# A change to a kernel

A Trainium2 kernel in Tile. Each change is traced through the code before it is run; then its result is given, and at the end why.

## The inputs

From the reference program:

~~~python
D_MODEL = 1024
BATCH = 1
SEQ = 512
DEPTH = 2
MLSTM_HEADS = 4
MLSTM_DH = 64
MLSTM_CHUNK = 64
CONV_K = 4
HGRN_HEADS = 4
HGRN_DK = 64
HGRN_DV = 64
HGRN_CHUNK = 32
SWA_Q_HEADS = 8
SWA_KV_HEADS = 2
SWA_DH = 64
WINDOW = 128
ROPE_THETA = 500000.0
ROT_DIM = SWA_DH // 4
D_FF = 4 * D_MODEL
PLE_DIM = 256
EPS = 1e-6
MLSTM_W = MLSTM_HEADS * MLSTM_DH
HGRN_KW = HGRN_HEADS * HGRN_DK
HGRN_VW = HGRN_HEADS * HGRN_DV
SWA_QW = SWA_Q_HEADS * SWA_DH
SWA_KVW = SWA_KV_HEADS * SWA_DH
MIX_W = MLSTM_W + HGRN_VW + SWA_QW
IN_SPLITS = (MLSTM_W, MLSTM_W, MLSTM_W, MLSTM_W, MLSTM_HEADS, MLSTM_HEADS,
             HGRN_KW, HGRN_KW, HGRN_VW, HGRN_VW, SWA_QW, SWA_KVW, SWA_KVW)
IN_W = 4 * MLSTM_W + 2 * MLSTM_HEADS + 2 * HGRN_KW + 2 * HGRN_VW + SWA_QW + 2 * SWA_KVW
HEAD_DIM = 64
MIX_WIDTH = D_MODEL
A_HEADS = 4
DIFF_QK_DIM = HEAD_DIM // 2
DIFF_V_DIM = HEAD_DIM
B_HEADS = 6
C_HEADS = 6
DILATED_PATTERNS = ((128, 1), (512, 4), (2048, 16))
Q_BLOCK = 128
D_FF_2 = 2816
def setup_inputs(seed=0):
    out = dict(first_inputs(seed))
    for name, value in second_inputs(seed + 1).items():
        if name != "x":
            out[name + "_2"] = value
    return out
def setup_inputs(seed=0):
    import zlib
    import numpy as np
    out = dict(_drawn_inputs(seed))
    spreads = {}
    factors = {'mlstm_conv_b': 6.907,
     'mlstm_norm_g': 3.499,
     'hgrn_lb_logits': 8.0,
     'hgrn_norm_g': 3.157,
     'swa_q_norm_g': 8.0,
     'swa_k_norm_g': 8.0,
     'swa_sinks': 5.84,
     'ple_norm_g': 7.245,
     'ple_post_norm_g': 2.716,
     'b_mod_2': 4.057,
     'g_attn_2': 8.0,
     'diff_lambda_2': 8.0,
     'subln_g_2': 36.64,
     'forget_bias_2': 30.765,
     'g_mlp_2': 8.0,
     'conv_b_2': 8.0,
     'g_final_2': 8.308}
    for name, (base, spread) in spreads.items():
        noise = np.random.default_rng([zlib.crc32(name.encode()), seed]).standard_normal(out[name].shape)
        drawn = base * np.exp(spread * noise) if base else spread * noise
        out[name] = jnp.asarray(drawn.astype(out[name].dtype))
    for name, factor in factors.items():
        out[name] = (out[name] * factor).astype(out[name].dtype)
    return out
~~~

## The kernel

This version passes the check below. Parts that the changes do not touch are left out, as marked.

~~~python
import math
from contextlib import ExitStack, contextmanager
import numpy as np
import concourse.bass as bass
import concourse.tile as tile
from concourse import mybir
F32 = mybir.dt.float32
F32R = mybir.dt.float32r
BF16 = mybir.dt.bfloat16
I32 = mybir.dt.int32
AF = mybir.ActivationFunctionType
ALU = mybir.AluOpType
# ... lines 13 to 15 left out
P = 128
S = 512
NT = S // P
D = 1024
NF = D // P
DEPTH = 2
EPS = 1e-6
SUB_EPS = 1e-5
BIG = -1.0e30
HSLOT = 1056
FULL = (slice(0, S),)
HALVES = (slice(0, S // 2), slice(S // 2, S))
# ... lines 28 to 35 left out
NF2 = DFF2 // P
CH2 = (6, 6, 5, 5)
def _rows(ap, shape):
    return ap.broadcast_to(shape)
class Builder:
    def __init__(self, ctx, tc, d, out, cfg=None):
        self.tc, self.nc, self.d, self.out = tc, tc.nc, d, out
        self.cfg = cfg or {}
        nc = self.nc
        pool = lambda n, **k: ctx.enter_context(tc.tile_pool(name=n, bufs=1, **k))
        self.cp, self.gp, self.wp = pool("cp"), pool("gp"), pool("wp")
        self.pp, self.dp = pool("pp", space=PSUM), pool("dp", space=DRAM)
        cp = self.cp
        self.sets = ("A", "B")
        self.nmm, self.banks = 0, ("mm",)
        self.x = []
        for i in range(NF):
            t = cp.tile([P, S], F32, name=f"x{i}")
            nc.sync.dma_start(t, d["xT"][:, i * S:(i + 1) * S])
            self.x.append(t)
        self.ident = cp.tile([P, P], F32, name="ident")
        nc.gpsimd.dma_start(self.ident, d["c_ident"])
# ... lines 58 to 63 stand in the diff
        return self.gp.tile([P, S], dt, name="slot" + which, tag=which, bufs=16)
    @contextmanager
    def wide(self):
        self.banks = ("mm", "S", "T")
        yield
        self.banks = ("mm",)
    def mm(self):
        self.nmm += 1
        return self.ps(self.banks[self.nmm % len(self.banks)])
    def tmp(self, pool):
        return pool.tile([P, S], F32, name="tmp", tag="tmp", bufs=4)
    def ps(self, tag, shape=(P, S), name=None):
        bufs = {'mm': 3, 'S': 2, 'T': 2, 'o': 1}[tag]
        return self.pp.tile(list(shape), F32, name=name or "ps_" + tag, tag="ps_" + tag, bufs=bufs)
    def rsqrt(self, pool, out, src, scale, eps, n, name, part=P):
        nc = self.nc
        v = pool.tile([P, n], F32, name=name + "_v", tag="rs_v%d" % n, bufs=2)[:part]
        t = pool.tile([P, n], F32, name=name + "_t", tag="rs_t%d" % n, bufs=2)[:part]
        nc.vector.tensor_scalar(v, src, scale, eps, ALU.mult, ALU.add)
        oi = out.bitcast(I32)
        nc.vector.tensor_scalar(oi, v.bitcast(I32), 1, None, ALU.arith_shift_right)
        nc.vector.tensor_scalar(oi, oi, -1, 0x5F3759DF, ALU.mult, ALU.add)
        for _ in range(3):
            nc.vector.tensor_tensor(t, out, out, ALU.mult)
            nc.vector.scalar_tensor_tensor(t, t, -0.5, v, ALU.mult, ALU.mult)
            nc.vector.scalar_tensor_tensor(out, t, 1.5, out, ALU.add, ALU.mult)
    def split(self, hi, lo, src, eng=None):
# ... lines 91 to 108 stand in the diff
        for i, (ah, al, bh, bl) in enumerate(prs):
            nc.tensor.matmul(out, ah, bh, start=i == 0, stop=False)
            nc.tensor.matmul(out, ah, bl, start=False, stop=False)
            nc.tensor.matmul(out, al, bh, start=False, stop=i == n - 1)
# ... lines 113 to 164 stand in the diff
        if bc:
# ... lines 166 to 182 stand in the diff
        nc = self.nc
        pos = pool.tile([P, NT], I32, name="pos")
        nc.gpsimd.dma_start(pos, self.d["posT"])
# ... lines 186 to 216 left out
        r3 = r.rearrange("p (t f) -> p t f", f=8)
        c3_ = rc.rearrange("p (t f) -> p t f", f=8)
        nc.scalar.activation(self.cc[:, :, 0:8], c3_, AF.Sin)
# ... lines 220 to 242 stand in the diff
            nc.gpsimd.dma_start(t, self.d["row1"][l, off:off + n].partition_broadcast(P))
            return t
        def tok_sink(off, n, dst):
            b = bias(off, n)
            return lambda t, pt: nc.vector.scalar_tensor_tensor(dst(t), pt, rt[:, t:t + 1], b, ALU.mult, ALU.add)
        yf = {}
        def feat_sink(base):
            def sink(m, pt, sl):
                j = base + m
                if j < 4:
                    t = self.slot(Y)
                    y = t
                else:
                    t = mp.tile([P, S + 4], F32, name=f"yf{j}")
                    y = t[:, 4:S + 4]
                nc.vector.tensor_tensor(y, pt, R, ALU.mult)
                nc.scalar.activation(y, y, AF.Identity, bias=fv[:, j:j + 1])
                yf[j] = t
            return sink
        def feat(g):
            self.feat_group(self.wload("w_f1", l * 4 + g, 8 * 256), 8, 2, act, feat_sink(2 * g))
        ysw = [mp.tile([P, 768], F32, name=f"ysw{t}") for t in range(NT)]
        for g in range(3):
            w = self.wload("w_t1", l * 3 + g, 8 * 256)
# ... lines 267 to 294 left out
        sp = ctx.enter_context(self.pool(f"ml{l}"))
        ml = self.mlstm(l, mp, sp, yf, yv, yg, fv, fb)
        next(ml)
        for _ in range(9):
            next(hg)
        for _ in range(4):
            next(ml)
        gh = row[:, 0:512]
        nc.vector.tensor_scalar(gh, gh, 0.5, None, ALU.mult)
        for name, off, dst, silu in (("w_hg1", O_HG, gg, True), ("w_mo1", O_MO, gm, False)):
            w = self.wload(name, l, 8 * 256)
            b = bias(off, 256)
            def gate_sink(t, pt, b=b, dst=dst, silu=silu):
                z = dst[t]
                nc.vector.scalar_tensor_tensor(z, pt, rt[:, t:t + 1], b, ALU.mult, ALU.add)
                th = self.tmp(mp)[:, 0:256]
                nc.scalar.activation(th, z, AF.Tanh, scale=0.5)
                if silu:
                    nc.vector.scalar_tensor_tensor(th, th, 1.0, z, ALU.add, ALU.mult)
                    nc.vector.tensor_tensor(z, th, gh[:, 256:512], ALU.mult)
                else:
                    nc.vector.scalar_tensor_tensor(z, th, 1.0, gh[:, 0:256], ALU.add, ALU.mult)
            self.tok_group(w, 8, 256, act, gate_sink)
        sub = lambda y, i: [y[t][:, i * P:i * P + P] for t in range(NT)]
        sink = lambda m, pt, sl: nc.vector.tensor_tensor(self.x[m][:, sl], self.x[m][:, sl], pt, ALU.add)
        act = [self.to_feat(X, sub(ysw, i), "S") for i in range(4)]
        for g in range(2):
            self.feat_group(self.wload("w_oa1", l * 2 + g, 4 * 512), 4, 4, act, sink, 4 * g)
        for _ in hg:
            pass
        self.hgrn_out(gg)
        act = [self.to_feat(X, sub(gg, i)) for i in range(2)]
        self.feat_group(self.wload("w_oh1", l, 2 * 1024), 2, 8, act, sink)
# ... lines 328 to 334 stand in the diff
        for t in range(NT):
            nc.tensor.transpose(pt[:, t * P:t * P + P], src[t], self.ident)
        h, lo = self.slot(which, F32R), self.slot(which, F32R)
        self.split(h, lo, pt)
        return h, lo
    def swa(self, l, mp, sp, ysw, row):
# ... lines 341 to 347 left out
        for t in range(NT):
            for a, b in ((0, 8), (8, 10)):
                sq = self.tmp(mp)[:, 0:(b - a) * 64]
                nc.scalar.activation(sq, ysw[t][:, a * 64:b * 64], AF.Square)
                nc.vector.tensor_reduce(ssq[:, t * 10 + a:t * 10 + b], sq.rearrange("p (h e) -> p h e", e=64),
                                        AX.X, ALU.add)
        rr = sp.tile([P, NT * 10], F32, name="sw_r")
        self.rsqrt(sp, rr, ssq, 1.0 / 64, EPS, NT * 10, "sw")
# ... lines 356 to 380 left out
        for t in range(NT):
            k0 = max(0, t - 1) * P
            w = (t + 1) * P - k0
            tt = slice(t * P, t * P + P)
# ... lines 385 to 392 left out
                pt = self.ps("S")[:, :w]
# ... lines 394 to 419 left out
    def hgrn(self, l, mp, yf, yhi):
        nc = self.nc
        X, Y = self.sets
        sp = mp
# ... lines 424 to 439 left out
        tmp = lambda: self.tmp(mp)
# ... lines 441 to 443 left out
        for i in range(2):
# ... lines 445 to 463 left out
            th = tmp()
# ... lines 465 to 468 left out
            ee = sp.tile([P, NT], F32, name=f"hg_ee{i}")
# ... lines 470 to 481 left out
            kt = sp.tile([P, 3 * P], F32, name=f"hg_kt{i}")
            nc.scalar.copy(kt, pt[:, 0:3 * P])
            q_.append(q); k_.append(k); G_.append(G); qG.append(qg); kt_.append(kt); eE.append(ee)
        st = [[None] + [sp.tile([P, P], F32, name=f"hg_st{i}{c}") for c in range(3)] for i in range(2)]
# ... lines 486 to 499 left out
        A = [self.slot(Y) for h in range(4)]
# ... lines 501 to 506 left out
        for lev in range(8):
            h = 64 >> lev
            ops = []
            for i in range(2):
                if lev < 7:
# ... lines 512 to 515 left out
                    if h > 1:
                        mid = g4[:, :, 0, h - 1:h].broadcast_to([P, ns, h])
# ... lines 518 to 532 left out
                pt = self.ps("S")
# ... lines 534 to 573 left out
        for u in range(2):
            sq = tmp()
# ... lines 576 to 587 left out
    def mlstm(self, l, mp, sp, yf, yv, yg, fv, fb):
        nc = self.nc
        X, Y = self.sets
        pi, pf = self.ps("T"), self.ps("T")
        for t in range(NT):
            tt = slice(t * P, t * P + P)
# ... lines 594 to 599 left out
        B, nm = f, e
# ... lines 601 to 604 left out
        nc.scalar.activation(e, e, AF.Ln, bias=one)
# ... lines 606 to 611 left out
        md = self.dp.tile([1, 4 * S], F32, name=f"ml_md{l}")
        nc.gpsimd.dma_start(md.rearrange("o (h s) -> (o h) s", h=4), M)
        pc = self.ps("T")
        for t in range(NT):
            tt = slice(t * P, t * P + P)
# ... lines 617 to 622 left out
        cw, cb = fv[:, 8:24], fv[:, 24:28]
# ... lines 624 to 629 left out
        qk = {}
        for i in (0, 2, 1, 3):
# ... lines 632 to 638 left out
            th = sp.tile([P, S], F32, name="ml_W", tag="ml_W", bufs=2)
# ... lines 640 to 647 left out
        for h in range(4):
# ... lines 649 to 656 left out
            for j in range(NT):
                w = S - j * P
                js = slice(j * P, j * P + P)
# ... lines 660 to 664 left out
                if j < NT - 1:
                    nc.scalar.activation(W[:, P:w], Mb[:, j * P + P:S], AF.Exp, bias=aj, scale=-1.0)
                Pj = sp.tile([P, w], F32, name=f"ml_P{j}", tag=f"ml_P{j}", bufs=1)
                nc.vector.tensor_tensor(Pj, pt, W, ALU.mult)
                Ps.append(Pj)
            po = self.ps("T")
# ... lines 671 to 674 left out
            nc.scalar.copy(nS[:, :, h, :], po[:, 0:264].rearrange("p (t e) -> p t e", e=66))
            yield
    def mlstm_out(self, mp, sp, gm):
# ... lines 678 to 685 left out
        for u in range(2):
            sq = self.tmp(mp).rearrange("p (a e) -> p a e", e=64)
            nc.scalar.activation(sq, num[:, u * 8:u * 8 + 8, 0:64], AF.Square)
            nc.vector.tensor_reduce(ssq[:, u * 8:u * 8 + 8], sq, AX.X, ALU.add)
# ... lines 690 to 692 left out
        self.rsqrt(sp, rs, ssq, 1.0 / 64, EPS, 16, "ml")
        nc.vector.tensor_tensor(rs, rs, r, ALU.mult)
        for t in range(NT):
            for h in range(4):
# ... lines 697 to 710 stand in the diff
            def sink(m, pt, sl):
# ... lines 712 to 719 stand in the diff
                self.feat_group(self.wload("w_up1", l * 16 + c * 2 + g, 8 * 256), 8, 2, act, sink)
            acts[c] = out
# ... lines 722 to 738 stand in the diff
            self.mod_part(l, fp, (c - 1) * 6, c * 6)
            down(c - 1)
        pe = []
# ... lines 742 to 771 stand in the diff
        th = pool.tile([P, D], F32, name="sc_th", tag="wm", bufs=2)
        nc.scalar.activation(th, self.sc, AF.Tanh, scale=0.5)
        nc.vector.scalar_tensor_tensor(self.sc, th, 1.0, self.sc, ALU.add, ALU.mult)
        nc.vector.tensor_scalar(self.sc, self.sc, 0.5, None, ALU.mult)
    def mod_part(self, l, pool, j0, j1):
        nc = self.nc
        for j in range(j0, j1):
            w = pool.tile([P, D], F32, name="wm", tag="wm", bufs=2)
            nc.sync.dma_start(w, self.d["w_mod"][l][:, j * D:j * D + D])
            nc.vector.tensor_tensor_reduce(w, w, self.sc, 1.0, 0.0, ALU.mult, ALU.add, accum_out=self.mod[l][:, j:j + 1])
    def block2_consts(self, pool):
        nc = self.nc
        lv = lambda n, w: self.load_vec(pool, n, None, [P, w], n)
        self.c_caus = lv("c_caus", S)
        self.c_dil = lv("c_dil", S)
        self.ra = lv("c_ropea", NT * 64)
        self.rb = lv("c_ropeb", NT * 128)
        self.identb = pool.tile([P, P], BF16, name="identb")
# ... lines 790 to 822 stand in the diff
        a = mp.tile([P, 256], F32, name="rp_a", tag="rp_a", bufs=6)[:, :w]
        b = mp.tile([P, 256], F32, name="rp_b", tag="rp_b", bufs=2)[:, :w]
        hv = lambda ap: ap.rearrange("p (h e) -> p h e", e=2 * half)
        base = t * 4 * half
        bc = lambda lo, hi: tab[:, base + lo:base + hi].unsqueeze(1).broadcast_to([P, nh, hi - lo])
        p3, a3, b3 = hv(pt), hv(a), hv(b)
        nc.vector.tensor_tensor(a3, p3, bc(0, 2 * half), ALU.mult)
        nc.vector.tensor_tensor(b3[:, :, 0:half], p3[:, :, half:], bc(2 * half, 3 * half), ALU.mult)
        nc.vector.tensor_tensor(b3[:, :, half:], p3[:, :, 0:half], bc(3 * half, 4 * half), ALU.mult)
        nc.gpsimd.tensor_tensor(a, a, b, ALU.add)
        return a
    def rope_proj(self, mp, w, act, tab, half, dst):
        nc = self.nc
        a = {}
        def sink(t, pt):
            a[t] = self.rope_group(mp, pt, t, tab, half, 128 // half)
        self.tok_group(w, 8, 256, act, sink)
        for f in range(2):
            tp = self.ps("mm")
            for t in range(NT):
                nc.tensor.transpose(tp[:, t * P:t * P + P], a[t][:, f * P:f * P + P], self.ident)
            nc.scalar.copy(dst[f], tp)
    def softmax_block(self, mp, q, k, t, in1, scale, tri=False, row=None):
        nc = self.nc
        w = (t + 1) * P
        pt = self.ps("S")[:, :w]
        nc.tensor.matmul(pt, q[:, t * P:w], k[:, 0:w], start=True, stop=not tri,
                         tile_position=None if row is None else (row, 0))
# ... lines 851 to 853 left out
        st = mp.tile([P, 2], F32, name="at_st", tag="at_st", bufs=8)
        nc.vector.tensor_tensor_reduce(s, pt, in1, 1.0, -3.0e38, ALU.add, ALU.max, accum_out=st[:, 0:1])
        nc.vector.tensor_scalar(st[:, 0:1], st[:, 0:1], -scale, None, ALU.mult)
        nc.scalar.activation(s, s, AF.Exp, bias=st[:, 0:1], scale=scale, accum_out=st[:, 1:2])
        return s, st[:, 1:2]
    def pv(self, mp, s, t, po, v):
        nc = self.nc
        w = (t + 1) * P
        tp = self.ps("T")
        for c in range(t + 1):
            nc.tensor.transpose(tp[:, c * P:c * P + P], s[:, c * P:c * P + P], self.ident)
        pT = mp.tile([P, S], F32, name="at_pT", tag="at_pT", bufs=3)[:, :w]
# ... lines 866 to 884 stand in the diff
            self.tok_group(w, 8, cn, act, lambda t, pt: nc.scalar.copy(yc[t][:, c0:c0 + cn], pt))
        pf = self.ps("o")
        for t in range(NT):
            nc.tensor.transpose(pf[0:6, t * P:t * P + P], yc[t][:, 384:390], self.ident)
# ... lines 889 to 895 left out
        nc.scalar.activation(e, e, AF.Ln, bias=one)
        nc.vector.scalar_tensor_tensor(f, f, 0.0, e, ALU.min, ALU.subtract)
        nc.vector.tensor_tensor_scan(f, self.ones[0:6, 0:1].broadcast_to([6, S]), f, 0.0, ALU.mult, ALU.add)
# ... lines 899 to 901 left out
        for t in reversed(range(NT)):
            po = self.ps("o")
            den = mp.tile([P, 6], F32, name="at_den", tag="at_den", bufs=2)
            for h in range(6):
# ... lines 906 to 909 left out
                s, dn = self.softmax_block(mp, qk[h // 2][b:b + 64], qk[3 + h // 2][b:b + 64], t, fbt[:, :w], 0.125, True)
# ... lines 911 to 953 left out
        def attend(t):
            po = self.ps("o")
            den = mp.tile([P, 4], F32, name="df_den", tag="df_den", bufs=2)
            for h in range(4):
                m0 = 2 * h
                b0, b1 = (m0 % 4) * 32, (m0 % 4) * 32 + 32
                qt, kt = qka[m0 // 4], qka[2 + m0 // 4]
# ... lines 961 to 971 left out
            sq = self.tmp(mp)[:, 0:256].rearrange("p (h e) -> p h e", e=64)
            nc.scalar.activation(sq, o3, AF.Square)
            ssq = mp.tile([P, 4], F32, name="df_ssq", tag="df_ssq", bufs=2)
            nc.vector.tensor_reduce(ssq, sq, AX.X, ALU.add)
            r = mp.tile([P, 4], F32, name="df_r", tag="df_r", bufs=2)
            self.rsqrt(mp, r, ssq, 1.0 / 64, SUB_EPS, 4, "df")
# ... lines 978 to 980 left out
        yo = [self.slot(X)[:, 0:256] for t in range(NT)]
        wo = None
        def sink(m, pt, sl):
            nc.vector.scalar_tensor_tensor(self.x[m][:, sl], pt, mod[:, 16 + m:17 + m], self.x[m][:, sl],
                                           ALU.mult, ALU.add)
        for sl in HALVES:
            ts = range(sl.start // P, sl.stop // P)
            for t in ts:
                attend(t)
            if wo is None:
                for g in range(4):
                    self.feat_group(self.wload("w_oa2", l * 4 + g, 6 * 256), 6, 2, act, sink, 2 * g)
                wo = self.wload("w_ob2", l, 2 * 1024)
                aa = [(self.slot(Y, F32R), self.slot(Y, F32R)) for _ in range(2)]
            for i in range(2):
                pt = self.ps("T")[:, 0:S // 2]
                for u, t in enumerate(ts):
# ... lines 998 to 1059 stand in the diff
def build(tc, d, out, cfg=None):
# ... lines 1061 to 1086 stand in the diff
    for c in widths:
        g = w[:, o:o + c].reshape(K // P, P, c).transpose(1, 0, 2)
        if kind == "f":
            g = g.reshape(P, K // P, c // P, P).transpose(0, 2, 1, 3)
        out.append(g.reshape(P, -1))
# ... lines 1092 to 1096 left out
def pack(inp):
    a = {k: np.asarray(v) for k, v in inp.items()}
    f = {}
    f["xT"] = a["x"][0].T.reshape(NF, P, S).transpose(1, 0, 2).reshape(P, -1)
    f["pT"] = a["p"][:, 0].transpose(0, 2, 1).reshape(DEPTH, 2, P, S).transpose(0, 2, 1, 3).reshape(DEPTH, P, -1)
    f["posT"] = a["positions"][0].reshape(NT, P).T
    f["vec1"] = np.stack([np.concatenate([_feat(a[n][l]) for n in
                                          ("in_norm_g", "mlp_norm_g", "ple_norm_g", "ple_post_norm_g")], 1)
                          for l in range(DEPTH)])
    off = np.cumsum([0, 256, 256, 256, 256, 4, 4, 256, 256, 256, 256, 512, 128, 128])
    cols = {n: np.arange(off[i], off[i + 1]) for i, n in
            enumerate(("mq", "mk", "mv", "mo", "mi", "mf", "hq", "hf", "hi", "hg", "sq", "sk", "sv"))}
    perm = np.concatenate([np.arange(h * 64, h * 64 + 64) for h in SWA_ORDER])
    cols["sq"] = cols["sq"][perm]
    tok = np.concatenate([cols[n] for n in ("sq", "sk", "sv", "mv", "mi", "mf", "hi", "mo", "hg")])
    feat = np.concatenate([cols[n] for n in ("hf", "hq", "mq", "mk")])
    w_t, w_mv, w_hi, w_mo, w_hg, w_f, w_oa, w_oh, w_ob, w_up, w_dn, w_pp, w_pg = ([] for _ in range(13))
    row, rowg, fe = [], [], []
    for l in range(DEPTH):
# ... lines 1116 to 1130 left out
        cw = a["mlstm_conv_w"][l].reshape(4, 4, P).transpose(2, 1, 0).reshape(P, 16)
# ... lines 1132 to 1145 left out
    n2 = {n: [] for n in ("w_c2", "w_va2", "w_vb2", "w_b2", "w_bv2", "w_a2", "w_av2", "w_oa2", "w_ob2", "w_up2", "w_dn2_6",
                          "w_dn2_5", "row2", "conv2")}
    for l in range(DEPTH):
# ... lines 1149 to 1157 left out
        wo = a["w_out_2"][l]
# ... lines 1159 to 1209 left out
~~~

## The check

Each version is built for the chip and then run in the instruction-level simulator with its race detector on. The run must end, and the outputs must be finite and agree with the reference within bounds. A version can fail by a data race, a semaphore race, a deadlock, NaN or inf, wrong values, a read of memory that it has not written, or a refusal by the build. The simulator fills memory that was never written with NaN and refuses most reads of bytes that still belong to an earlier tile. Tile gives a tile its slot at its first write; tiles of one tag take their slots in the order in which the code first writes them, while other ready work may be reordered; a deadlock over slots is found when the kernel is built. The race detector takes semaphore waits and drains, with what follows from them, as order. Queue order serves between TensorE's matmuls and transposes, except in the row-tile case below; on another engine it does not order a compute instruction's write after an earlier compute instruction's read, whatever the distance. It also counts as data races, when nothing orders them, two engines on one PSUM bank and 32-partition quadrant, reads included; two matmuls from different row tiles of one tiling mode into one bank and quadrant; and two Pool instructions in which different Q7 cores both read or both write the same 16 partitions, the cores being counted from each operand's start partition. A wait on an engine's compute instruction covers its earlier compute instructions. Most reads of SBUF or PSUM bytes last written under another tensor's name are refused, padding included.

## Change 1, to the kernel above

~~~diff
--- before.py
+++ after.py
@@ -58,6 +58,8 @@
         self.ones = cp.tile([P, P], F32, name="ones")
         nc.vector.memset(self.ones, 1.0)
         self.mod = [cp.tile([P, 48], F32, name=f"mod{l}") for l in range(DEPTH)]
+        self.v1 = [self.load_vec(cp, "vec1", l, [P, 32], f"vec1_{l}", eng=nc.scalar) for l in range(DEPTH)]
+        self.v2 = [self.load_vec(cp, "vec2", l, [P, 64], f"vec2_{l}") for l in range(DEPTH)]
     def pool(self, name):
         return self.tc.tile_pool(name=name, bufs=1, reuse_waits="tile")
     def slot(self, which, dt=F32):
@@ -91,18 +93,31 @@
         nc = self.nc
         nc.scalar.copy(hi, src)
         nc.vector.tensor_tensor(lo, src, hi.bitcast(F32), ALU.subtract)
-    def wload(self, name, idx, n):
+    def wload(self, name, idx, n, pool=None):
         nc, wp = self.nc, self.wp
-        hs = []
+        hs, step = [], n // 2
         with self.tc.high_priority():
             for j in range(2):
-                raw = wp.tile([P, HSLOT], F32, name="wr", tag="wr", bufs=3)[:, :n // 2]
-                nc.sync.dma_start(raw, self.d[name][idx][:, j * n // 2:(j + 1) * n // 2])
-                hi = wp.tile([P, HSLOT], F32R, name="wh", tag="wh", bufs=4)[:, :n // 2]
-                lo = wp.tile([P, HSLOT], F32R, name="wl", tag="wl", bufs=4)[:, :n // 2]
-                self.split(hi, lo, raw)
-                hs.append((hi, lo))
-        return hs
+                raw = wp.tile([P, HSLOT], F32, name="wr", tag="wr", bufs=3)[:, :step]
+                nc.sync.dma_start(raw, self.d[name][idx][:, j * step:(j + 1) * step])
+                if pool is None:
+                    hi = wp.tile([P, HSLOT], F32R, name="wh", tag="wh", bufs=4)[:, :step]
+                    lo = wp.tile([P, HSLOT], F32R, name="wl", tag="wl", bufs=4)[:, :step]
+                    self.split(hi, lo, raw)
+                    hs.append((hi, lo))
+                    continue
+                for o in range(0, step, S):
+                    c = min(S, step - o)
+                    hi, lo = self.mtile(pool)
+                    self.split(hi[:, :c], lo[:, :c], raw[:, o:o + c])
+                    hs.append((hi, lo))
+        if pool is None:
+            return lambda o, c: tuple(t[:, o % step:o % step + c] for t in hs[o // step])
+        per = -(-step // S)
+        return lambda o, c: tuple(t[:, o % step % S:o % step % S + c] for t in hs[o // step * per + o % step // S])
+    def mtile(self, pool):
+        return (pool.tile([P, S], F32R, name="m_h", tag="m_h", bufs=self.nm),
+                pool.tile([P, S], F32R, name="m_l", tag="m_l", bufs=self.nm))
     def mm3(self, out, prs):
         nc = self.nc
         n = len(prs)
@@ -113,52 +128,47 @@
     def feat_group(self, w, kt, ng, act, sink, m0=0, parts=FULL):
         for sl in parts:
             for m in range(ng):
-                wh, wl = w[m // (ng // 2)]
-                o = (m % (ng // 2)) * kt * P
                 pt = self.mm()[:, :sl.stop - sl.start]
-                self.mm3(pt, [(wh[:, o + k * P:o + k * P + P], wl[:, o + k * P:o + k * P + P],
-                               act[k][0][:, sl], act[k][1][:, sl]) for k in range(kt)])
+                self.mm3(pt, [w((m * kt + k) * P, P) + (act[k][0][:, sl], act[k][1][:, sl]) for k in range(kt)])
                 sink(m0 + m, pt, sl)
     def tok_group(self, w, kt, c, act, sink):
         for t in range(NT):
             pt = self.mm()[:, :c]
             tt = slice(t * P, t * P + P)
-            prs = []
-            for k in range(kt):
-                wh, wl = w[k // (kt // 2)]
-                o = (k % (kt // 2)) * c
-                prs.append((act[k][0][:, tt], act[k][1][:, tt], wh[:, o:o + c], wl[:, o:o + c]))
-            self.mm3(pt, prs)
+            self.mm3(pt, [(act[k][0][:, tt], act[k][1][:, tt]) + w(k * c, c) for k in range(kt)])
             sink(t, pt)
-    def norm_stats(self, pool, xs, n, eps, name, parts=FULL, tag="n_R"):
-        nc = self.nc
-        acc = pool.tile([P, S], F32, name=name + "_acc", tag="n_acc", bufs=1)
-        R = pool.tile([P, S], F32, name=name + "_R", tag=tag, bufs=1)
-        rt = pool.tile([P, NT], F32, name=name + "_rt", tag="n_rt", bufs=2)
+    def norm_stats(self, pool, xs, n, eps, sl, R, rt):
+        nc = self.nc
+        acc = pool.tile([P, S], F32, name="n_acc", tag="n_acc", bufs=1)
+        ts = range(sl.start // P, sl.stop // P)
+        w = sl.stop - sl.start
+        for i, x in enumerate(xs):
+            if i == 0:
+                nc.scalar.activation(acc[:, sl], x[:, sl], AF.Square)
+                continue
+            sq = self.tmp(pool)
+            nc.scalar.activation(sq[:, sl], x[:, sl], AF.Square)
+            if i < len(xs) - 1:
+                nc.vector.tensor_tensor(acc[:, sl], sq[:, sl], acc[:, sl], ALU.add)
+        pt = self.ps("o")
+        for t in ts:
+            tt = slice(t * P, t * P + P)
+            nc.tensor.matmul(pt[:, t:t + 1], acc[:, tt], self.ones[:, 0:1], start=True, stop=False)
+            nc.tensor.matmul(pt[:, t:t + 1], sq[:, tt], self.ones[:, 0:1], start=False, stop=True)
+        rv = rt[:, ts[0]:ts[-1] + 1]
+        self.rsqrt(pool, rv, pt[:, ts[0]:ts[-1] + 1], 1.0 / n, eps, len(ts), "n")
+        dg = self.tmp(pool)
+        for t in ts:
+            nc.vector.tensor_scalar(dg[:, t * P:t * P + P], self.ident, rt[:, t:t + 1], None, ALU.mult)
+        pr = self.ps("o")
+        nc.tensor.matmul(pr[:, :w], self.ones, dg[:, sl], start=True, stop=True)
+        nc.scalar.copy(R[:, sl], pr[:, :w])
+    def norm_R(self, pool, xs, tag="n_R", parts=FULL):
+        R = pool.tile([P, S], F32, name=tag, tag=tag, bufs=1)
+        rt = pool.tile([P, NT], F32, name="n_rt", tag="n_rt", bufs=2)
         for sl in parts:
-            ts = range(sl.start // P, sl.stop // P)
-            w = sl.stop - sl.start
-            for i, x in enumerate(xs):
-                if i == 0:
-                    nc.scalar.activation(acc[:, sl], x[:, sl], AF.Square)
-                    continue
-                sq = self.tmp(pool)
-                nc.scalar.activation(sq[:, sl], x[:, sl], AF.Square)
-                if i < len(xs) - 1:
-                    nc.vector.tensor_tensor(acc[:, sl], sq[:, sl], acc[:, sl], ALU.add)
-            pt = self.ps("o")
-            for t in ts:
-                tt = slice(t * P, t * P + P)
-                nc.tensor.matmul(pt[:, t:t + 1], acc[:, tt], self.ones[:, 0:1], start=True, stop=False)
-                nc.tensor.matmul(pt[:, t:t + 1], sq[:, tt], self.ones[:, 0:1], start=False, stop=True)
-            self.rsqrt(pool, rt[:, ts[0]:ts[-1] + 1], pt[:, ts[0]:ts[-1] + 1], 1.0 / n, eps, len(ts), name)
-            dg = self.tmp(pool)
-            for t in ts:
-                nc.vector.tensor_scalar(dg[:, t * P:t * P + P], self.ident, rt[:, t:t + 1], None, ALU.mult)
-            pr = self.ps("o")
-            nc.tensor.matmul(pr[:, :w], self.ones, dg[:, sl], start=True, stop=True)
-            nc.scalar.copy(R[:, sl], pr[:, :w])
-        return R, rt
+            self.norm_stats(pool, xs, D, EPS, sl, R, rt)
+        return R
     def load_vec(self, pool, name, idx, shape, tag, bufs=1, dt=F32, bc=None, eng=None):
         t = pool.tile(shape, dt, name=tag, tag=tag, bufs=bufs)
         src = self.d[name] if idx is None else self.d[name][idx]
@@ -166,17 +176,45 @@
             src = src.partition_broadcast(bc)
         (eng or self.nc.gpsimd).dma_start(t, src)
         return t
-    def hsplit(self, which, g):
-        nc = self.nc
-        act = []
+    def hsplit(self, act, g, sl):
+        nc = self.nc
         for i in range(NF):
-            h, l = self.slot(which, F32R), self.slot(which, F32R)
-            nc.scalar.activation(h, self.x[i], AF.Copy, scale=g[:, i:i + 1])
-            nc.vector.scalar_tensor_tensor(l, self.x[i], g[:, i:i + 1], h.bitcast(F32), ALU.mult, ALU.subtract)
-            act.append((h, l))
-        return act
+            h, l = act[i][0][:, sl], act[i][1][:, sl]
+            nc.scalar.activation(h, self.x[i][:, sl], AF.Copy, scale=g[:, i:i + 1])
+            nc.vector.scalar_tensor_tensor(l, self.x[i][:, sl], g[:, i:i + 1], h.bitcast(F32), ALU.mult, ALU.subtract)
+    def pairs(self, sets):
+        return [(self.slot(w, F32R), self.slot(w, F32R)) for w in sets]
+    def pre_scaled(self, g, sets, R=None, rt=None):
+        st = {}
+        def half(pool, sl, all_=False):
+            if not st:
+                st["act"] = self.pairs(sets)
+                st["R"] = R if R is not None else pool.tile([P, S], F32, name="n_R", tag="n_R", bufs=1)
+                st["rt"] = rt if rt is not None else pool.tile([P, NT], F32, name="n_rt", tag="n_rt", bufs=2)
+            self.hsplit(st["act"], g, sl)
+            self.norm_stats(pool, self.x, D, EPS, sl, st["R"], st["rt"])
+        half.st = st
+        return half
+    def pre_normed(self, g, shift, sets):
+        st, nc = {}, self.nc
+        def half(pool, sl):
+            if not st:
+                st["act"] = self.pairs(sets)
+            R = pool.tile([P, S], F32, name="n_R", tag="n_R", bufs=1)
+            rt = pool.tile([P, NT], F32, name="n_rt", tag="n_rt", bufs=2)
+            self.norm_stats(pool, self.x, D, EPS, sl, R, rt)
+            for i in range(NF):
+                h, l = st["act"][i][0][:, sl], st["act"][i][1][:, sl]
+                t = self.tmp(pool)[:, sl]
+                nc.vector.scalar_tensor_tensor(t, self.x[i][:, sl], g[:, i:i + 1], R[:, sl], ALU.mult, ALU.mult)
+                nc.scalar.activation(h, t, AF.Identity, bias=shift[:, i:i + 1])
+                nc.vector.scalar_tensor_tensor(l, t, shift[:, i:i + 1], h.bitcast(F32), ALU.add, ALU.subtract)
+        half.st = st
+        return half
     def block1_consts(self, pool):
         nc, d = self.nc, self.d
+        self.R1 = pool.tile([P, S], F32, name="R1")
+        self.rt1 = pool.tile([P, NT], F32, name="rt1")
         self.c_swam = self.load_vec(pool, "c_swam", None, [P, 256], "c_swam")
         self.c_lvl = self.load_vec(pool, "c_lvl", None, [P, 7 * 64], "c_lvl", dt=I32)
     def rope1(self, pool):
@@ -220,23 +258,32 @@
         nc.scalar.activation(self.ss[:, :, 8:16], r3, AF.Sin)
         nc.vector.tensor_copy(self.cc[:, :, 8:16], self.cc[:, :, 0:8])
         nc.vector.tensor_scalar(self.ss[:, :, 0:8], self.ss[:, :, 8:16], -1.0, None, ALU.mult)
-    def block1_layer(self, l):
+    def pre_in1(self, l):
+        X, _ = self.sets if l == 0 else self.sets[::-1]
+        return self.pre_scaled(self.v1[l][:, 0:8], (X,) * NF, self.R1, self.rt1)
+    def block1_layer(self, l, nxt):
+        if l == 0:
+            pre = self.pre_in1(0)
+            with self.pool("st") as sp:
+                for sl in FULL:
+                    pre(sp, sl)
+        else:
+            pre = self.pre1
+        _, Y = self.sets
         with self.pool(f"b1m{l}") as mp:
-            self.mixers1(l, mp)
+            mid = self.pre_scaled(self.v1[l][:, 8:16], (Y,) * NF, self.R1, self.rt1)
+            self.mixers1(l, mp, pre.st["act"], mid)
         if self.cfg.get("stop") == ("mix1", l):
             return
-        with self.pool(f"b1f{l}") as fp:
-            with self.wide():
-                self.mlp1(l, fp)
+        with self.pool(f"b1f{l}") as fp, self.wide():
+            self.mlp1(l, fp, mid.st["act"], nxt)
         self.sets = self.sets[::-1]
-    def mixers1(self, l, mp):
+    def mixers1(self, l, mp, act, nxt):
         nc = self.nc
         X, Y = self.sets
-        vec = self.load_vec(mp, "vec1", l, [P, 32], "vec1", eng=nc.scalar)
+        R, rt = self.R1, self.rt1
         fv = self.load_vec(mp, "feat1", l, [P, 28], "feat1")
         fb = self.load_vec(mp, "fbias1", l, [4, 1], "fbias1")
-        act = self.hsplit(X, vec[:, 0:8])
-        R, rt = self.norm_stats(mp, self.x, D, EPS, "n1")
         row = self.load_vec(mp, "row1g", l, [P, ROW1G], "row1g", bc=P)
         def bias(off, n):
             t = mp.tile([P, 264], F32, name="brow", tag="brow", bufs=2)[:, :n]
@@ -328,7 +375,10 @@
         self.mlstm_out(mp, sp, gm)
         ctx.close()
         act = [self.to_feat(X, sub(gm, i)) for i in range(2)]
-        self.feat_group(self.wload("w_ob1", l, 2 * 1024), 2, 8, act, sink)
+        wo = self.wload("w_ob1", l, 2 * 1024)
+        for sl in HALVES:
+            self.feat_group(wo, 2, 8, act, sink, 0, (sl,))
+            nxt(mp, sl)
     def to_feat(self, which, src, tag="T"):
         nc = self.nc
         pt = self.ps(tag)
@@ -697,14 +747,13 @@
                 g = gm[t][:, h * 64:h * 64 + 64]
                 nc.vector.scalar_tensor_tensor(g, nS[:, t, h, 0:64], rs[:, t * 4 + h:t * 4 + h + 1], g,
                                                ALU.mult, ALU.mult)
-    def mlp1(self, l, fp):
+    def mlp1(self, l, fp, act, nxt):
         nc, d = self.nc, self.d
         X, Y = self.sets
-        vec = self.load_vec(fp, "vec1", l, [P, 32], "vec1")
-        act = self.hsplit(Y, vec[:, 8:16])
-        R, _ = self.norm_stats(fp, self.x, D, EPS, "n2")
-        R2 = R
-        nc.scalar.activation(R2, R, AF.Square)
+        vec = self.v1[l]
+        self.nm = 8
+        R2 = self.R1
+        nc.scalar.activation(R2, R2, AF.Square)
         acts = {}
         def up(c):
             out = []
@@ -712,8 +761,7 @@
                 r = self.tmp(fp)
                 nc.scalar.activation(r, pt, AF.Relu)
                 nc.vector.tensor_tensor(r, r, r, ALU.mult)
-                h = fp.tile([P, S], F32R, name="m_h", tag="m_h", bufs=8)
-                lo = fp.tile([P, S], F32R, name="m_l", tag="m_l", bufs=8)
+                h, lo = self.mtile(fp)
                 self.split(h, lo, r)
                 out.append((h, lo))
             for g in range(2):
@@ -722,17 +770,22 @@
         self.silu_c(fp)
         yt = lambda: fp.tile([P, S], F32, name="yacc", tag="yacc", bufs=NF)
         yacc = [yt() for m in range(NF)]
+        pre = self.pre_scaled(vec[:, 16:24], (X,) * NF, R2 if l == DEPTH - 1 else None)
         def down(c):
             def sink(m, pt, sl):
                 if c == 0:
                     nc.scalar.copy(yacc[m], pt)
                 else:
-                    nc.vector.tensor_tensor(yacc[m], yacc[m], pt, ALU.add)
+                    nc.vector.tensor_tensor(yacc[m][:, sl], yacc[m][:, sl], pt, ALU.add)
                 if c == 7:
-                    nc.vector.tensor_tensor(yacc[m], yacc[m], R2, ALU.mult)
-                    nc.vector.tensor_tensor(self.x[m], self.x[m], yacc[m], ALU.add)
-            for g in range(2):
-                self.feat_group(self.wload("w_dn1", l * 16 + c * 2 + g, 4 * 512), 4, 4, acts[c], sink, 4 * g)
+                    nc.vector.tensor_tensor(yacc[m][:, sl], yacc[m][:, sl], R2[:, sl], ALU.mult)
+                    nc.vector.tensor_tensor(self.x[m][:, sl], self.x[m][:, sl], yacc[m][:, sl], ALU.add)
+            ws = [self.wload("w_dn1", l * 16 + c * 2 + g, 4 * 512) for g in range(2)]
+            for sl in HALVES if c == 7 else FULL:
+                for g in range(2):
+                    self.feat_group(ws[g], 4, 4, acts[c], sink, 4 * g, (sl,))
+                if c == 7:
+                    pre(fp, sl)
         up(0)
         for c in range(1, 8):
             up(c)
@@ -742,30 +795,38 @@
         for k in range(2):
             raw = self.tmp(fp)
             nc.gpsimd.dma_start(raw, d["pT"][l][:, k * S:k * S + S])
-            h = fp.tile([P, S], F32R, name="p_h", tag="m_h", bufs=8)
-            lo = fp.tile([P, S], F32R, name="p_l", tag="m_l", bufs=8)
+            h, lo = self.mtile(fp)
             self.split(h, lo, raw)
             pe.append((h, lo))
         self.mod_part(l, fp, 42, 48)
+        self.mod_done(l)
         down(7)
-        act = self.hsplit(X, vec[:, 16:24])
+        act, R = pre.st["act"], pre.st["R"]
         ee = [yt() for m in range(NF)]
         self.feat_group(self.wload("w_pp1", l, 2 * 1024), 2, 8, pe, lambda m, pt, sl: nc.scalar.copy(ee[m], pt))
-        R, _ = self.norm_stats(fp, self.x, D, EPS, "n3")
         def gsink(m, pt, sl):
             z = self.tmp(fp)[:, sl]
             nc.vector.tensor_tensor(z, pt, R[:, sl], ALU.mult)
             nc.scalar.activation(z, z, AF.Tanh, scale=0.5)
             nc.vector.scalar_tensor_tensor(ee[m][:, sl], z, 1.0, ee[m][:, sl], ALU.add, ALU.mult)
             nc.vector.tensor_tensor(self.x[m][:, sl], self.x[m][:, sl], ee[m][:, sl], ALU.add)
-        Re, _ = self.norm_stats(fp, ee, D, EPS, "ne", tag="n_Re")
-        gh = fp.tile([P, 8], F32, name="gpost_h")
-        nc.vector.tensor_scalar(gh, vec[:, 24:32], 0.5, None, ALU.mult)
+        Re = self.norm_R(fp, ee, "n_Re")
+        gh = vec[:, 24:32]
+        nc.vector.tensor_scalar(gh, gh, 0.5, None, ALU.mult)
         for m in range(NF):
             nc.vector.scalar_tensor_tensor(ee[m], ee[m], gh[:, m:m + 1], Re, ALU.mult, ALU.mult)
-        for g in range(4):
-            self.feat_group(self.wload("w_pg1", l * 4 + g, 8 * 256), 8, 2, act, gsink, 2 * g,
-                            HALVES if l == DEPTH - 1 and g == 3 else FULL)
+        ws = [self.wload("w_pg1", l * 4 + g, 8 * 256, fp if g >= 2 else None) for g in range(4)]
+        for sl in HALVES:
+            for g in range(4):
+                self.feat_group(ws[g], 8, 2, act, gsink, 2 * g, (sl,))
+            if nxt:
+                nxt(fp, sl)
+    def mod_done(self, l):
+        nc, mod, vec = self.nc, self.mod[l], self.v2[l]
+        nc.vector.tensor_tensor(mod, mod, vec[:, 16:64], ALU.add)
+        nc.vector.scalar_tensor_tensor(mod[:, 8:16], mod[:, 8:16], 1.0, vec[:, 0:8], ALU.add, ALU.mult)
+        nc.vector.scalar_tensor_tensor(mod[:, 32:40], mod[:, 32:40], 1.0, vec[:, 8:16], ALU.add, ALU.mult)
+        nc.vector.tensor_scalar(mod[:, 40:48], mod[:, 40:48], 0.5, None, ALU.mult)
     def silu_c(self, pool):
         nc = self.nc
         self.sc = self.load_vec(pool, "c_row", None, [P, D], "sc", bc=P)
@@ -790,33 +851,16 @@
         nc.scalar.copy(self.identb, self.ident)
         self.trib = pool.tile([P, P], BF16, name="trib")
         nc.scalar.copy(self.trib, self.c_caus[:, 3 * P:])
-    def norm_mod(self, pool, which, g, shift, name):
-        nc = self.nc
-        act = [(self.slot(which, F32R), self.slot(which, F32R)) for _ in range(NF)]
-        for sl in HALVES:
-            R, _ = self.norm_stats(pool, self.x, D, EPS, name, (sl,))
-            for i in range(NF):
-                h, l = act[i][0][:, sl], act[i][1][:, sl]
-                t = self.tmp(pool)[:, sl]
-                nc.vector.scalar_tensor_tensor(t, self.x[i][:, sl], g[:, i:i + 1], R[:, sl], ALU.mult, ALU.mult)
-                nc.scalar.activation(h, t, AF.Identity, bias=shift[:, i:i + 1])
-                nc.vector.scalar_tensor_tensor(l, t, shift[:, i:i + 1], h.bitcast(F32), ALU.add, ALU.subtract)
-        return act
-    def block2_layer(self, l):
-        nc = self.nc
+    def pre_in2(self, l):
+        return self.pre_normed(self.mod[l][:, 8:16], self.mod[l][:, 0:8], ("B",) * NF)
+    def block2_layer(self, l, pre, nxt):
+        mid = self.pre_normed(self.mod[l][:, 32:40], self.mod[l][:, 24:32], ("B",) * 6 + ("A",) * 2)
         with self.pool(f"b2m{l}") as mp:
-            vec = self.load_vec(mp, "vec2", l, [P, 64], "vec2")
-            mod = self.mod[l]
-            nc.vector.tensor_tensor(mod, mod, vec[:, 16:64], ALU.add)
-            nc.vector.scalar_tensor_tensor(mod[:, 8:16], mod[:, 8:16], 1.0, vec[:, 0:8], ALU.add, ALU.mult)
-            nc.vector.scalar_tensor_tensor(mod[:, 32:40], mod[:, 32:40], 1.0, vec[:, 8:16], ALU.add, ALU.mult)
-            nc.vector.tensor_scalar(mod[:, 40:48], mod[:, 40:48], 0.5, None, ALU.mult)
-            self.mixers2(l, mp)
+            self.mixers2(l, mp, pre.st["act"], mid)
         if self.cfg.get("stop") == ("mix2", l):
             return
-        with self.pool(f"b2f{l}") as fp:
-            with self.wide():
-                self.mlp2(l, fp)
+        with self.pool(f"b2f{l}") as fp, self.wide():
+            self.mlp2(l, fp, mid.st["act"], nxt)
     def rope_group(self, mp, pt, t, tab, half, nh):
         nc = self.nc
         w = nh * 2 * half
@@ -866,19 +910,20 @@
         nc.scalar.copy(pT, tp[:, :w])
         for c in range(t + 1):
             nc.tensor.matmul(po, pT[:, c * P:c * P + P], v(c), start=c == 0, stop=c == t)
-    def mixers2(self, l, mp):
-        nc = self.nc
-        X, Y = self.sets
+    def mixers2(self, l, mp, act, nxt):
+        nc = self.nc
+        X, Y = "B", "A"
         mod = self.mod[l]
         lam_init = 0.8 - 0.6 * math.exp(-0.3 * l)
         row = self.load_vec(mp, "row2", l, [P, ROW2], "row2", bc=P)
         fb = self.load_vec(mp, "fbias2", l, [6, 1], "fbias2")
-        act = self.norm_mod(mp, X, mod[:, 8:16], mod[:, 0:8], "n4")
         qk = [self.slot(Y) for m in range(6)]
-        for g in range(3):
-            w = self.wload("w_c2", l * 3 + g, 8 * 256)
-            self.feat_group(w, 8, 2, act, lambda m, pt, sl: nc.scalar.copy(qk[m][:, sl], pt), 2 * g,
-                            HALVES if g == 0 else FULL)
+        ws = [self.wload("w_c2", l * 3 + g, 8 * 256) for g in range(2)]
+        qk_sink = lambda m, pt, sl: nc.scalar.copy(qk[m][:, sl], pt)
+        for sl in HALVES:
+            for g in range(2):
+                self.feat_group(ws[g], 8, 2, act, qk_sink, 2 * g, (sl,))
+        self.feat_group(self.wload("w_c2", l * 3 + 2, 8 * 256), 8, 2, act, qk_sink, 4)
         yc = [mp.tile([P, 390], F32, name=f"yc{t}") for t in range(NT)]
         for name, c0, cn in (("w_va2", 0, 196), ("w_vb2", 196, 194)):
             w = self.wload(name, l, 8 * cn)
@@ -998,62 +1043,83 @@
                     nc.tensor.transpose(pt[:, u * P:u * P + P], yo[t][:, i * P:i * P + P], self.ident)
                 self.split(aa[i][0][:, sl], aa[i][1][:, sl], pt)
             self.feat_group(wo, 2, 8, aa, sink, 0, (sl,))
-    def mlp2(self, l, fp):
-        nc = self.nc
-        X, Y = self.sets
+            nxt(mp, sl)
+    def mlp2(self, l, fp, act, nxt):
+        nc = self.nc
         mod = self.mod[l]
+        self.nm = 12
         cv = self.load_vec(fp, "conv2", l, [P, 4 * NF2], "conv2")
-        act = self.norm_mod(fp, Y, mod[:, 32:40], mod[:, 24:32], "n5")
         acts = {}
         offs = np.cumsum((0,) + CH2)
+        chunk = [c for c in range(len(CH2)) for _ in range(CH2[c])]
+        def up1(j, w, parts):
+            cw = cv[:, 4 * j:4 * j + 4]
+            gp = fp.tile([P, S + 2], F32, name="c_g", tag="c_g", bufs=2)
+            z = self.tmp(fp)
+            h, lo = self.mtile(fp)
+            nc.gpsimd.memset(gp[:, 0:2], 0.0)
+            def sink(m, pt, sl):
+                a, b = sl.start, sl.stop
+                zz = z[:, sl]
+                if m == 0:
+                    nc.scalar.copy(gp[:, a + 2:b + 2], pt)
+                    nc.vector.tensor_scalar(zz, gp[:, a:b], cw[:, 0:1], cw[:, 3:4], ALU.mult, ALU.add)
+                    nc.vector.scalar_tensor_tensor(zz, gp[:, a + 1:b + 1], cw[:, 1:2], zz, ALU.mult, ALU.add)
+                    nc.vector.scalar_tensor_tensor(zz, gp[:, a + 2:b + 2], cw[:, 2:3], zz, ALU.mult, ALU.add)
+                    th = self.tmp(fp)[:, sl]
+                    nc.scalar.activation(th, zz, AF.Tanh, scale=0.5)
+                    nc.vector.scalar_tensor_tensor(zz, th, 1.0, zz, ALU.add, ALU.mult)
+                else:
+                    nc.vector.tensor_tensor(zz, zz, pt, ALU.mult)
+                    self.split(h[:, sl], lo[:, sl], zz)
+            for sl in parts:
+                yield lambda: self.feat_group(w, 8, 2, act, sink, 0, (sl,))
+            acts.setdefault(chunk[j], []).append((h, lo))
         def up(c):
-            out = []
-            for j in range(offs[c], offs[c + 1]):
-                w = self.wload("w_up2", l * NF2 + j, 8 * 256)
-                cw = cv[:, 4 * j:4 * j + 4]
-                gp = fp.tile([P, S + 2], F32, name="c_g", tag="c_g", bufs=2)
-                z = self.tmp(fp)
-                h = fp.tile([P, S], F32R, name="m_h", tag="m_h", bufs=12)
-                lo = fp.tile([P, S], F32R, name="m_l", tag="m_l", bufs=12)
-                nc.gpsimd.memset(gp[:, 0:2], 0.0)
-                def sink(m, pt, sl):
-                    a, b = sl.start, sl.stop
-                    zz = z[:, sl]
-                    if m == 0:
-                        nc.scalar.copy(gp[:, a + 2:b + 2], pt)
-                        nc.vector.tensor_scalar(zz, gp[:, a:b], cw[:, 0:1], cw[:, 3:4], ALU.mult, ALU.add)
-                        nc.vector.scalar_tensor_tensor(zz, gp[:, a + 1:b + 1], cw[:, 1:2], zz, ALU.mult, ALU.add)
-                        nc.vector.scalar_tensor_tensor(zz, gp[:, a + 2:b + 2], cw[:, 2:3], zz, ALU.mult, ALU.add)
-                        th = self.tmp(fp)[:, sl]
-                        nc.scalar.activation(th, zz, AF.Tanh, scale=0.5)
-                        nc.vector.scalar_tensor_tensor(zz, th, 1.0, zz, ALU.add, ALU.mult)
-                    else:
-                        nc.vector.tensor_tensor(zz, zz, pt, ALU.mult)
-                        self.split(h[:, sl], lo[:, sl], zz)
-                self.feat_group(w, 8, 2, act, sink, 0, HALVES if j == 0 else FULL)
-                out.append((h, lo))
-            acts[c] = out
+            js = range(offs[c], offs[c + 1])
+            if c == 0:
+                two = [up1(j, self.wload("w_up2", l * NF2 + j, 8 * 256), HALVES) for j in js[:2]]
+                for sl in HALVES:
+                    for u in two:
+                        next(u)()
+                for u in two:
+                    next(u, None)
+                js = js[2:]
+            for j in js:
+                for u in up1(j, self.wload("w_up2", l * NF2 + j, 8 * 256), FULL):
+                    u()
         def down(c):
             def sink(m, pt, sl):
                 nc.vector.scalar_tensor_tensor(self.x[m][:, sl], pt, mod[:, 40 + m:41 + m], self.x[m][:, sl],
                                                ALU.mult, ALU.add)
-            for g in range(4):
-                w = self.wload(f"w_dn2_{CH2[c]}", l * CH2.count(CH2[c]) * 4 + (c % 2) * 4 + g, CH2[c] * 256)
-                self.feat_group(w, CH2[c], 2, acts[c], sink, 2 * g, HALVES if c == 3 and g == 3 else FULL)
+            kt = CH2[c]
+            ld = lambda g: self.wload(f"w_dn2_{kt}", l * CH2.count(kt) * 4 + (c % 2) * 4 + g, kt * 256,
+                                      fp if c == 3 and g >= 2 else None)
+            if c < 3:
+                for g in range(4):
+                    self.feat_group(ld(g), kt, 2, acts[c], sink, 2 * g)
+                return
+            ws = [ld(g) for g in range(4)]
+            for sl in HALVES:
+                for g in range(4):
+                    self.feat_group(ws[g], kt, 2, acts[c], sink, 2 * g, (sl,))
+                if nxt:
+                    nxt(fp, sl)
         up(0)
         for c in range(1, 4):
             up(c)
             down(c - 1)
         down(3)
-    def final(self, pool):
-        nc = self.nc
-        g = self.load_vec(pool, "gfin", None, [P, 8], "gfin")
-        for sl in HALVES:
-            R, _ = self.norm_stats(pool, self.x, D, EPS, "nf", (sl,))
+    def final(self):
+        nc = self.nc
+        g = self.load_vec(self.cp, "gfin", None, [P, 8], "gfin")
+        def half(pool, sl):
+            R = self.norm_R(pool, self.x, parts=(sl,))
             for i in range(NF):
-                o = pool.tile([P, S // 2], F32, name="fo", tag="fo", bufs=8)
+                o = self.tmp(pool)[:, sl]
                 nc.vector.scalar_tensor_tensor(o, self.x[i][:, sl], g[:, i:i + 1], R[:, sl], ALU.mult, ALU.mult)
                 nc.sync.dma_start(self.out[:, i * S + sl.start:i * S + sl.stop], o)
+        return half
     def dump(self):
         for i in range(NF):
             self.nc.sync.dma_start(self.out[:, i * S:(i + 1) * S], self.x[i])
@@ -1061,26 +1127,27 @@
     with ExitStack() as ctx:
         b = Builder(ctx, tc, d, out, cfg)
         cfg = cfg or {}
+        l1, l2 = cfg.get("l1", [0, 1]), cfg.get("l2", [0, 1])
+        fin = None if cfg.get("nofinal") else b.final()
+        pre = b.pre_in2(l2[0]) if l2 else None
         with b.pool("b1c") as pool:
             b.c1 = pool
             b.block1_consts(pool)
-            for l in cfg.get("l1", range(DEPTH)):
-                b.block1_layer(l)
-        if cfg.get("l1") == []:
-            with b.pool("md") as pool:
-                b.silu_c(pool)
-                for l in range(DEPTH):
-                    b.mod_part(l, pool, 0, 48)
+            for l in l1:
+                if l == l1[-1]:
+                    nxt = pre or fin
+                else:
+                    nxt = b.pre1 = b.pre_in1(l + 1)
+                b.block1_layer(l, nxt)
         with b.pool("b2c") as pool:
-            if cfg.get("l2", [0]):
+            if l2:
                 b.block2_consts(pool)
-            for l in cfg.get("l2", range(DEPTH)):
-                b.block2_layer(l)
+            for l in l2:
+                nxt = fin if l == l2[-1] else b.pre_in2(l + 1)
+                b.block2_layer(l, pre, nxt)
+                pre = nxt
         if cfg.get("nofinal"):
             b.dump()
-        else:
-            with b.pool("fin") as pool:
-                b.final(pool)
 def _grp(w, widths, kind):
     K, N = w.shape
     out, o = [], 0
~~~

### Trace

1. Hunks in order.
- `__init__`: `v1`, `v2` loaded into `cp` once per layer, 128 and 256 bytes per partition each.
- `wload`: optional `pool`; splits go either to `wh`/`wl` (4 slots each) or to `m_h`/`m_l` (`self.nm` slots). It returns an accessor `w(o, c)`.
- `feat_group`, `tok_group`: use the accessor.
- `norm_stats`: handles one half, with `R` and `rt` passed in; `norm_R` wraps it.
- `hsplit`, `pairs`, `pre_scaled`, `pre_normed`: an activation set is filled half by half, and its slots are created at the first call.
- `block1_consts`: `R1`, `rt1`. `pre_in1`, `block1_layer`: choose slot sets and pass `nxt`.
- `mixers1` tail: `w_ob1` in halves, each followed by `nxt`.
- `mlp1`: `nm = 8`; `down(7)` in halves with `pre`; `w_pg1` in halves with `nxt`. `mod_done` is moved here.
- Block 2: `pre_in2`, the `mid` set of 12 B and 4 A slots, `mixers2` fixed at X="B", Y="A", `mlp2` with `nm = 12`, `final` as a half callback, new `build` wiring.

2. The accessor indices. For `w_pg1`, n = 2048 and step = 1024, so without a pool `w(o, 128)` takes `hs[o // 1024]` at `o % 1024`. For m=0,k=0, o=0; for m=0,k=7, o=896; for m=1,k=7, o=1920, half 1, column 896. The removed code gives the same. With a pool, per = 2; o=1920 gives `hs[1*2 + 896//512]` = `hs[3]`, column 384, which is the last 128 of a 512 tile. For `w_dn2_5`, n = 1280, step = 640, per = 2: o=512 gives `hs[1]` column 0, inside c=128; o=640 gives `hs[2]`. No 128-wide slice crosses 512. The indices agree.

3. Weight slots. Are four `wh` enough where two loads are held over two halves? `down(7)`, `mixers2` (two loads of `w_c2`) and `up(0)` in `mlp2` each hold 2 loads × 2 = 4 of 4. In `w_pg1`, g=0,1 take 4 `wh`, and g=2,3 take 2 × 4 = 8 `m_h`, equal to `nm = 8`; `acts[7]` and `pe` were last read by `down(7)` and `w_pp1`, before `w_pg1`. In `mlp2` `down(3)`, kt=5 gives 4 per load, 8 in all, plus `acts[3]` with 5: 13 against 12. By order, `acts[2]` is released after `down(2)`, and the last of the 8 wants a slot whose tile is in `acts[3]`. CH2 is (6, 6, 5, 5), and for c=3 the load is n = 5*256 = 1280, step 640, pieces 512 and 128, so four pairs per load. Eight weights plus five acts is 13 over 12. Does this block? `w_dn2` g=3's last piece needs one `acts[3]` tile released, and every `acts[3]` tile is read in half 1 by all g, g=3 included, which itself needs that piece. This is a second candidate cycle. `m_h` in `mlp2` is `bufs=self.nm` = 12, so the count stands.

4. `R1` reuse. In `mlp1(1)`, `pre` gets R2 itself. `down(7)` half 0 reads `R2[:, 0:256]` in the sink, then `norm_stats` writes the same columns; half 1 reads 256:512. For l=0 a fresh `n_R` is taken, and `nxt` writes `R1` during `w_pg1`, when gsink reads `n_R`. The values stay intact.

5. `mod_done(l)` stands after `mod_part(l, fp, 42, 48)`, so all 48 columns are written; `v2` is loaded in `__init__`. `pre_in2(l2[0])` only takes views of `self.mod[0]`, and its first reads come in `mlp1(1)`, after `mod_done(0)`. Initialised.

6. Which slot sets are live in layer 0? `sets` = ("A","B"). The input set is A; `mid` is Y=B, 16 slots; `mlp1(0)`'s `pre` is X=A, 16 slots, read by `w_pg1`. `nxt` is `pre_in1(1)`, built while sets is still ("A","B"), so it takes `self.sets[::-1]`, X=B. `mid`'s B tiles were last read in `up(7)`. So B is free when `nxt` first writes, and the halves overlap as intended.

7. The same in layer 1. After layer 0, `self.sets = self.sets[::-1]` gives ("B","A"). `mid` is Y=A. `mlp1(1)` has `X, Y = self.sets`, so X="B", and `pre = self.pre_scaled(vec[:, 16:24], (X,) * NF, ...)` takes 8 pairs = 16 B slots, all of `bufs=16`. These tiles are `act` for `w_pg1`. Here `nxt = pre or fin` is `pre_in2(0)`, whose sets are `("B",) * NF`: another 16 B slots.

8. Does this block, or can later work go round it? The loop is: half 0, g=0..3; `nxt(fp, half 0)`; half 1, g=0..3. In `nxt`, `norm_stats` finishes, as it touches no slot tile. Then for i=0: `t = self.tmp(pool)` is written, and `nc.scalar.activation(h, t, ...)` needs a B slot. Every B slot belongs to an `act` tile still to be read by half 1, so `h` waits. The `tmp` tag has 4 slots: t for i=0..3 take them and each is held until its `h` and `l` are written. t for i=4 waits.

9. Could half 1 run first? Its matmuls need no B slot, and the weights are loaded. But its gsink does `z = self.tmp(fp)`, and tiles of one tag are first written in code order, so z of half 1 stands behind t for i=4..7. No half-1 sink can start, and no half-1 PSUM tile is released. In `wide`, the groups rotate over mm (3), S (2), T (2): 7 tiles. Half 1 has 4 × 2 = 8 groups, and over three tags at least one of S and T is asked for 3. So not all 8 matmul groups can be issued, and each group reads all eight `act` pairs. No `act` tile is ever released. The cycle is closed: h waits for act, act for the last groups, those for z, z for t4, t4 for h.

10. Back to step 3: for `down(3)` the waiting piece is the last of g=3. Half 1 for g=3 and half 0 for g=3 both need it, and both read all `acts[3]`. That is also a cycle, met later in the program.

11. Remaining places. `mixers2`'s `mid` needs 12 B beside the 4 `yo` tiles in B: 16. The A side, including `qka`, is partly in omitted lines and is left open. PSUM banks in `norm_stats` keep the "o" tag as before. `o = self.tmp(pool)[:, sl]` in `final` is written before its DMA.

12. Weighing: the B-slot cycle in `mlp1(1)` is certain on every schedule, since the order of `tmp` first writes fixes it, and it is met first. The `m_h` count of 13 over 12 in `mlp2` is a second one. A cycle over slots is found when the kernel is built. The forecast is a deadlock.

Verdict before the run: it deadlocks (chance of passing: 4 in 100).

### Result

The version deadlocked.

~~~text
DeadlockException: Deadlock detected!
Tile wh_14030 (needed by I-14032, InstTensorCopy from kernel.py::94) is waiting for a slot of tag 'wh' (without tag= or offset=, a tile's tag is its name) of pool 'wp' (bufs=4); all of that tag's slots are held by wh_13798, wh_13804, wh_13810, wh_13816.
Tile wr_14102 (needed by I-14103, InstDMACopy from kernel.py::102) is waiting for a slot of tag 'wr' (without tag= or offset=, a tile's tag is its name) of pool 'wp' (bufs=3); all of that tag's slots are held by wr_14028, wr_14034, wr_14096.
Tile ps_S_13625 (needed by I-13626, InstMatmult from kernel.py::125) is waiting for a slot of tag 'ps_S' (without tag= or offset=, a tile's tag is its name) of pool 'pp' (bufs=2); all of that tag's slots are held by ps_S_13445, ps_S_13535.
Tile ps_T_13655 (needed by I-13656, InstMatmult from kernel.py::125) is waiting for a slot of tag 'ps_T' (without tag= or offset=, a tile's tag is its name) of pool 'pp' (bufs=2); all of that tag's slots are held by ps_T_13475, ps_T_13565.
Tile slotB_13348 (needed by I-13415, InstActivation from kernel.py::210) is waiting for a slot of tag 'B' of pool 'gp' (bufs=16); all of that tag's slots are held by slotB_12625, slotB_12626, slotB_12627, slotB_12628, slotB_12629, slotB_12630, slotB_12631, slotB_12632, slotB_12633, slotB_12634, slotB_12635, slotB_12636, slotB_12637, slotB_12638, slotB_12639, slotB_12640.
Tile tmp_13429 (needed by I-13430, InstTensorScalarPtr from kernel.py::209) is waiting for a slot of tag 'tmp' (without tag= or offset=, a tile's tag is its name) of pool 'b1f1' (bufs=4); all of that tag's slots are held by tmp_13413, tmp_13417, tmp_13421, tmp_13425.
If the tiles on a line above must be live at the same time, raise bufs= for their tag or give some of them another tag.
  line 1272, in kernel: with tile.TileContext(nc, schedule_with_timeline_sim=True) as tc:
~~~

## Trying a fix

Steps 7 to 9 found this: `slotB_13348` waits on sixteen held B tiles, and `tmp_13429` and `ps_S_13625` wait behind it. Set A, free after `up(7)`, serves `pre` in both layers. Steps 3 and 10 found the hidden 13 over 12; `nm` needs one more.

~~~diff
--- before.py
+++ after.py
@@ -771,5 +771,5 @@
         yt = lambda: fp.tile([P, S], F32, name="yacc", tag="yacc", bufs=NF)
         yacc = [yt() for m in range(NF)]
-        pre = self.pre_scaled(vec[:, 16:24], (X,) * NF, R2 if l == DEPTH - 1 else None)
+        pre = self.pre_scaled(vec[:, 16:24], ("A",) * NF, R2 if l == DEPTH - 1 else None)
         def down(c):
             def sink(m, pt, sl):
@@ -1048,5 +1048,5 @@
         nc = self.nc
         mod = self.mod[l]
-        self.nm = 12
+        self.nm = 13
         cv = self.load_vec(fp, "conv2", l, [P, 4 * NF2], "conv2")
         acts = {}
~~~

In layer 1 `mid` leaves A after `up(7)`, so `pre` can fill it, and `nxt` finds B empty; layer 0 keeps its sets. In `down(3)`, 8 weight pairs and 5 `acts[3]` pairs now fit. The thirteenth pair costs 4 KiB per partition, which the printed tiles of `mlp2` seem to leave room for. The left-out lines of `mixers2` and their A slots remain the main risk, as that block had not been reached. Chance of passing: 72 in 100.

The patched version passed the check.

The run confirms that set A for `pre` cures the fault for the check; it was not run on a chip. It does not confirm "`nm` needs one more": 13 over 12 is the right count but no cycle, so `self.nm = 13` is not needed against a deadlock and gives up 4 KiB per partition, and no run tested that hunk alone. The change's halves stay. The other place to mend is `("B",) * NF` in `pre_in2`, with the sets of `mid` and `mixers2` swapped to match.

## Why change 1 failed

The deciding rule comes from the check's terms: tiles of one tag are first written in code order. The `z` tiles of half 1 therefore cannot pass the waiting `t` tiles, and the B tiles keep their last readers in half 1.

Before the change `norm_mod` took its activation slots after `mlp1` in code order, so no `w_pg1` group was still to come. Its first set was also another one: `self.sets` had been turned round twice, so X in `mixers2` was A, while `w_pg1` of layer 1 read B.

On a chip. The build stops while the instructions are being ordered, so no program exists and nothing reaches a chip.

The trace in hindsight. Steps 7 to 9 decided it. The message shows the waits for B, `tmp`, `ps_S` and `ps_T`; that the `z` tiles stand behind `tmp_13429` follows from the code order. The `wh` and `wr` lines are later loads that wait behind this cycle.

Steps 3 and 10 are false where they say "needs one `acts[3]` tile released" and "That is also a cycle". The 12 held include the four pairs of g=2, last read by half 1's g=2 groups, which need no piece of g=3. Even among the `acts[3]` tiles there is no cycle: the last piece `hs[3]` serves only m=1, k=4 (o=1152, column 512 of 640). In half 1, m=1, k=0 reads `acts[3][0]` with `hs[2]`, so that tile's last reader does not need the piece. The sinks of `down(3)` use no `tmp`, and the half-0 group that waits for the piece can open its PSUM tile, which leaves the others free.

Step 12's "second one" falls with it. The patched version has 13 slots there, so its pass does not test the count of 12; the argument rests on the code. Step 11 left the A side open on omitted lines, and the patched version passed with it.

To carry over. When a callback that fills a new activation set is moved between the two halves of a loop, check whether its slot tag is full of tiles that the second half still reads. If it is, the second half's last reads of those tiles must be able to run without waiting behind the callback's own tiles (here the last groups wait for PSUM tiles, those for `z`, and `z` behind `t`); otherwise, for one, give the new set another tag or more slots. For a tag that looks over-full, find each tile's own last reader, down to the k index, before calling it a cycle.
